# Attention layers and a gated RWKV-convolution layer over 512 tokens

A Trainium2 kernel in Tile, and a series of changes to it. Each change is traced through the code, then its result is given.

The kernel runs attention layers and then a layer that joins an RWKV recurrence with a depthwise convolution, over 512 tokens of width 1024. In that last layer `drive` walks a list of projection units and, between their steps, advances five generators: `chains`, `outs`, `solves`, `posts` and `ends`. `pair_out` makes the Gram products and token-major tiles of a head pair, `solve` inverts the triangular blocks of a group of two pairs, `chain` carries the state through eight 64-token chunks, and `post` normalises and gates. PE instructions keep the order in which `drive` issues them, Python counters such as `outs_done`, with the times that the generators yield, decide that order, and the tile framework derives the semaphores from the accesses. PSUM is handed out one bank per tile by role, with `ps`, `po`, `ca` and `cb` in this layer; a bank number below is the index given to `bank`.

## The inputs

The reference program's inputs, by name, type and shape:

~~~text
x: float32 [1, 512, 1024]
mem: float32 [1, 256, 1024]
w_in_a: float32 [1, 1024, 1536]
sink_a: float32 [1, 12]
w_in_b: float32 [1, 1024, 2560]
rpb_b: float32 [1, 12, 15, 31]
t5_table: float32 [32, 12]
w_mem_kv: float32 [2, 1024, 512]
w_out: float32 [2, 1024, 1024]
w_gu: float32 [2, 1024, 5632]
w_down: float32 [2, 2816, 1024]
norm_mix_pre: float32 [2, 1024]
norm_mix_post: float32 [2, 1024]
norm_mem: float32 [2, 1024]
norm_ffn_pre: float32 [2, 1024]
norm_ffn_post: float32 [2, 1024]
pre_mix_norm_2: float32 [1, 1024]
post_mix_norm_2: float32 [1, 1024]
pre_ffn_norm_2: float32 [1, 1024]
post_ffn_norm_2: float32 [1, 1024]
w_in_2: float32 [1, 1024, 7168]
mu_rkv_2: float32 [1, 3, 1024]
mu_wag_2: float32 [1, 3, 1024]
decay_w0_2: float32 [1, 1024]
decay_w1_2: float32 [1, 1024, 64]
decay_w2_2: float32 [1, 64, 1024]
a_0_2: float32 [1, 1024]
a_1_2: float32 [1, 1024, 64]
a_2_2: float32 [1, 64, 1024]
g_1_2: float32 [1, 1024, 128]
g_2_2: float32 [1, 128, 1024]
vres_mu_2: float32 [0, 1024]
vres_0_2: float32 [0, 1024]
vres_1_2: float32 [0, 1024, 32]
vres_2_2: float32 [0, 32, 1024]
k_k_2: float32 [1, 1024]
k_a_2: float32 [1, 1024]
r_k_2: float32 [1, 16, 64]
gn_w_2: float32 [1, 1024]
gn_b_2: float32 [1, 1024]
w_rwkv_out_2: float32 [1, 1024, 1024]
conv_dw_2: float32 [1, 31, 1024]
conv_b_2: float32 [1, 1024]
conv_ln_w_2: float32 [1, 1024]
conv_ln_b_2: float32 [1, 1024]
w_conv_out_2: float32 [1, 1024, 1024]
w_out_2: float32 [1, 1024, 1024]
ffn_w_gate_2: float32 [1, 1024, 2816]
ffn_w_up_2: float32 [1, 1024, 2816]
ffn_w_down_2: float32 [1, 2816, 1024]
~~~

## The kernel

This version passes the check below. Parts that the changes do not touch are left out, as marked.

~~~python
import itertools
import math
from contextlib import ExitStack
from functools import partial
import numpy as np
import concourse.bass as bass
import concourse.tile as tile
from concourse import mybir
from concourse.masks import make_identity
from concourse._compat import with_exitstack
F32 = mybir.dt.float32
F32R = mybir.dt.float32r
BF16 = mybir.dt.bfloat16
AF = mybir.ActivationFunctionType
ALU = mybir.AluOpType
AX = mybir.AxisListType
PSUM = bass.MemoryType.PSUM
DRAM = bass.MemoryType.DRAM
P = 128
T = 512
D = 1024
KD = D // P
NB = T // P
FF = 2816
KF = FF // P
HD = 64
NEG = -1e30
EPS = 1e-6
# ... lines 29 to 71 left out
def tile_two_blocks(ctx: ExitStack, tc: tile.TileContext, A, out):
    nc = tc.nc
    const = ctx.enter_context(tc.tile_pool(name="const", bufs=1))
    dram = ctx.enter_context(tc.tile_pool(name="dram", bufs=1, space=DRAM))
    st = ctx.enter_context(tc.tile_pool(name="st", bufs=4))
    big = ctx.enter_context(tc.tile_pool(name="big", bufs=1))
    psp = ctx.enter_context(tc.tile_pool(name="psp", bufs=1, space=PSUM))
    ident = const.tile([P, P], F32, name="ident")
    make_identity(nc, ident)
    neg_half = const.tile([P, 1], F32, name="neg_half")
    nc.gpsimd.memset(neg_half, -0.5)
    xs = dram.tile([T, D], F32, name="xs")
    xs2 = dram.tile([T, D], F32, name="xs2")
    nbd = dram.tile([3, P, 12, 256], F32, name="nbd")
    st.tile([P, 8], F32, name="pad", bufs=1)
    hT_h = big.tile([P, KD, T], F32R, name="hT_h")
    hT_l = big.tile([P, KD, T], F32R, name="hT_l")
    S = Ctx()
    BANKS = {"ps": [0, 1, 2, 3, 4], "po": [5, 6], "pd": [7]}
    turn = {}
    def bank(i):
        return psp.tile([P, T], F32, tag=f"p{i}", name=f"p{i}")
    def pst(role="ps"):
        turn[role] = turn.get(role, -1) + 1
        return bank(BANKS[role][turn[role] % len(BANKS[role])])
    W = {}
    W.update({n: ctx.enter_context(tc.tile_pool(name="w" + n, bufs=2)) for n in ("raw", "h", "l")})
# ... lines 99 to 101 left out
    def more_weights(es):
        W["more"] = es.enter_context(tc.tile_pool(name="wm", bufs=6))
        es.callback(lambda: W.update(more=None))
    def wpair(a, b):
# ... lines 106 to 110 left out
        return [p_.tile([P, a, b], F32R, tag="w" + n, name="w" + n) for p_, n in zip(pools, "hl")]
    def norm_pools(es, n=2):
        S.gp = es.enter_context(tc.tile_pool(name="gp", bufs=2))
        S.xp = es.enter_context(tc.tile_pool(name="xp", bufs=n))
        S.rows = {"xt": [S.xp], "hn": [S.xp]}
        S.bufs = n
    def row_tile(tag="xt"):
        r = S.rows[tag]
        r.append(r.pop(0))
        return r[0].tile([P, D], F32, tag=tag, name=tag, bufs=S.bufs)
    def wload(src, a, b, views=None, into=None):
        raw = W["raw"].tile([P, a, b], F32, tag="raw", name="raw")
# ... lines 123 to 130 left out
        return h, l
    def wcols(w, k0, nk, c0, nc_):
        return w[k0 * P : (k0 + nk) * P, c0 : c0 + nc_].rearrange("(k p) c -> p k c", p=P)
    def mm3(ps, lh, ll, rh, rl, start, stop):
        nc.tensor.matmul(ps, lhsT=lh, rhs=rh, start=start, stop=False)
        nc.tensor.matmul(ps, lhsT=lh, rhs=rl, start=False, stop=False)
        nc.tensor.matmul(ps, lhsT=ll, rhs=rh, start=False, stop=stop)
    def split(h, l, src, view=None):
        nc.scalar.activation(h, src, AF.Copy)
        nc.vector.tensor_tensor(l, src, h.bitcast(F32), ALU.subtract)
    def gload(g):
        t = S.gp.tile([P, D], F32, tag="g", name="g")
        nc.scalar.dma_start(t, g[None, :].to_broadcast([P, D]))
        return t
    def rstd_of(src):
        junk = S.xp.tile([P, D], BF16, tag="junk", name="junk", bufs=1)
        ss = st.tile([P, 2], F32, tag="ss", name="ss")
# ... lines 148 to 150 left out
        r = st.tile([P, 1], F32, tag="rstd", name="rstd")
# ... lines 152 to 156 left out
        return r
    def norm_T(xt, g, dst, defer=False):
        r = rstd_of([xt])
        hn = row_tile("hn")
# ... lines 161 to 171 left out
    def dst_plain(tb, H=None):
        h, l = H or (hT_h, hT_l)
        def f(j):
            sl = (slice(None), slice(4 * j, 4 * j + 4), slice(tb * P, tb * P + P))
            return [(h[sl], l[sl], lambda a: a.rearrange("p (k t) -> p k t", k=4))]
        return f
    TO_KEYS = ((lambda t: t[:, :384].rearrange("p (t r c) -> p r t c", t=3, c=16),
# ... lines 179 to 181 left out
    FROM_BLOCKS = ((lambda t: t.rearrange("p (r b c) -> p r b c", b=4, c=16),
                    lambda t: t.rearrange("p (b r c) -> p r b c", b=4, c=16)),)
    def rows_keys(t, kt):
        t = t.rearrange("(r w) d -> r w d", w=64)
        if kt == 3:
            return [(0, 64, t[:, 0:8, :]), (64, P, t[:, 56:64, :])]
        return [(0, P, t[:, 8 + 16 * kt : 24 + 16 * kt, :])]
    def rows_plain(t, tb):
        return [(0, P, t[tb * P : (tb + 1) * P, :])]
    def rows_perm(t, b):
        return [(0, P, t.rearrange("(r w) d -> r w d", w=64)[:, 16 * b : 16 * b + 16, :])]
    SQ = nc.gpsimd
# ... lines 194 to 207 left out
    TAIL = 4
    def proj_units(ws, early=False, ps=None):
        ps = ps or [pst() for _ in ws]
        for c in (slice(0, 256), slice(256, T)) if early else (slice(0, T),):
# ... lines 212 to 218 left out
    def ffn(wg, wu, wd, finish, mid=None, order=None):
        with ExitStack() as es:
            ffp = es.enter_context(tc.tile_pool(name="ff", bufs=1))
# ... lines 222 to 224 left out
            fT = ffp.tile([P, KF, T], F32, name="fT")
            for f in range(KF):
# ... lines 227 to 235 left out
                sg = ffp.tile([P, T], F32, tag="sg", name="sg", bufs=2)
# ... lines 237 to 241 left out
            fsp = es.enter_context(tc.tile_pool(name="fs", bufs=TAIL + 1))
            def stat(k):
                fh = fsp.tile([P, T], F32R, tag="fh", name="fh")
                fl = fsp.tile([P, T], F32R, tag="fl", name="fl")
                split(fh, fl, fT[:, k, :])
                return fh, fl
# ... lines 248 to 250 left out
        def step(k, tb, fh, fl, wh, wl):
            for n in range(2):
                mm3(acc[tb][n],
                    fh[:, tb * P : (tb + 1) * P], fl[:, tb * P : (tb + 1) * P],
                    wh[:, 0, n * T : (n + 1) * T], wl[:, 0, n * T : (n + 1) * T],
                    k == 0, k == nk - 1)
# ... lines 257 to 272 left out
    def mem_kv(i, g):
        S.memk = mkv.tile([P, 2, 256], F32, tag="memk", name="memk")
        S.memv = mkv.tile([P, 2, 256], F32, tag="memv", name="memv")
        mT = [wpair(4, 256) for _ in range(2)]
        def mt(k, cols=slice(0, 256)):
            return [t[:, k % 4, cols] for t in mT[k // 4]]
        def dst(mb):
            cols = slice(mb * P, mb * P + P)
            return lambda j: [(*(t[:, :, cols] for t in mT[j]), lambda a: a.rearrange("p (k t) -> p k t", k=4))]
# ... lines 282 to 302 left out
    def col_alt(o, s, lhsT, rhs, start, stop):
        nc.tensor.matmul(o[64 * s : 64 * s + 64], lhsT=lhsT, rhs=rhs, start=start, stop=stop,
                         tile_position=(0, 64 * s))
    halves_ = (slice(0, 64), slice(64, P))
    def split_keys(kd, kl, o):
        for s in range(2):
            for half in halves_:
                nc.scalar.activation(kd[half, s], o[halves_[s]], AF.Copy)
            nc.vector.tensor_tensor(kl[halves_[s]], o[halves_[s]], kd[halves_[s], s].bitcast(F32), ALU.subtract)
    def split_queries(ap, q):
        n = q.shape[1]
        qd = ap.tile([P, 2, n, P], F32R, tag="qd", name="qd", bufs=QD)
# ... lines 315 to 318 left out
    def mem_attention(i, qmT, b, ap):
        nm = st.tile([P, 2, 2], F32, tag="nm", name="nm")
        sm = st.tile([P, 2, 2], F32, tag="sm", name="sm")
        pr = ap.tile([P, 2, 2, 256], F32, tag="pr", name="prm", bufs=2)
# ... lines 323 to 338 left out
        for hp in range(2):
# ... lines 340 to 344 left out
            pt = ap.tile([P, 4, P], F32, tag="ptm", name="ptm", bufs=1)
# ... lines 346 to 352 left out
    def attention(b, grp, ap, nk, score, bias, init, values, wide, extra=None):
        nkt = nk // P
        pr = ap.tile([P, 6, nk], F32, tag="pr", name="pr", bufs=2)
        nm = st.tile([P, 6], F32, tag="nm6", name="nm6")
        sm = st.tile([P, 6], F32, tag="sm6", name="sm6")
# ... lines 358 to 366 left out
        if extra is not None:
            den = st.tile([P, 6], F32, tag="den", name="den", bufs=2)
# ... lines 369 to 377 left out
        for kt in range(nkt):
            for s in range(2):
# ... lines 380 to 382 left out
                pt = ap.tile([P, 384], F32, tag="pt", name="pt", bufs=PT_BUFS)
# ... lines 384 to 417 left out
    PT_BUFS = 4
    QD = 1
    PIPE = None, None
    OR0 = (0, 1, 2),(0, 2, 1)
    OR1 = (0, 1, 2), (0, 1, 2)
    def out_proj(w_res, tb, finish):
# ... lines 424 to 430 left out
        return lambda: finish(ps, tb)
    def v_proj(w, c0, ng, v):
        hl = [[wload(wcols(w, 4 * q, 4, c0 + 256 * g, 256), 4, 256) for q in range(2)] for g in range(ng)]
        for tb in range(NB):
# ... lines 435 to 442 left out
    def proj_T(w, cols, evac):
        for i, c0 in enumerate(cols):
            evac(i, proj_units([wload(wcols(w, 0, KD, c0, P), KD, P)])[0])
    def neighbourhood_bias():
        WP = 497
        nbs = dram.tile([16, 12, WP], F32, name="nbs")
        with tc.tile_pool(name="nb", bufs=1) as np_:
            R = np_.tile([12, 481], F32, name="R")
# ... lines 451 to 454 left out
            mask = np_.tile([P, 3, 2, 16], F32, name="mask")
            nc.scalar.dma_start(mask, A["c_nb_mask"])
            for h0 in range(0, 12, 4):
                raw = np_.tile([P, 4, 264], F32, tag="nraw", name="nraw")
# ... lines 459 to 462 left out
                for j in range(3):
                    var = np_.tile([P, 4, 2, P], F32, tag="nvar", name="nvar")
# ... lines 465 to 477 left out
    VEC = ["mu_r", "mu_k", "mu_v", "mu_w", "mu_a", "mu_g", "decay_w0", "a_0", "k_k", "k_a", "r_k",
           "gn_w", "gn_b", "conv_b", "conv_ln_w", "conv_ln_b"]
    def vectors(prm, dwc, der, blk, tri):
        with tc.tile_pool(name="vr", bufs=1) as vp_:
            vr = vp_.tile([P, P], F32, name="vr")
# ... lines 483 to 491 left out
            d1 = vp_.tile([124, 2, P], F32, name="d1")
# ... lines 493 to 503 left out
    with ExitStack() as es:
        norm_pools(es, 1)
        more_weights(es)
        mkv = es.enter_context(tc.tile_pool(name="mkv", bufs=1))
        g = gload(A["norm_mix_pre"][0])
        with tc.tile_pool(name="x0", bufs=NB, side="right") as x0:
            S.rows["hn"].append(x0)
            for tb in range(NB):
                xt = x0.tile([P, D], F32, tag="xt", name="xt")
# ... lines 513 to 515 left out
        t5d = dram.tile([32, 12, 512], F32, name="t5d")
        with tc.tile_pool(name="t5", bufs=1) as tp:
            oh = tp.tile([32, 512], F32, name="oh")
            nc.scalar.dma_start(oh, A["c_t5_oh"])
            tab = tp.tile([32, 12], F32, name="tab")
            nc.scalar.dma_start(tab, A["t5_table"])
            msk = tp.tile([12, 512], F32, name="msk")
# ... lines 523 to 525 left out
            f = tp.tile([12, 512], F32, name="f")
# ... lines 527 to 531 left out
        with tc.tile_pool(name="a0", bufs=1) as ap:
            qT = ap.tile([P, 6, T], F32, name="qT")
            kd = ap.tile([P, 2, 2, T], F32R, name="kd")
            kl = ap.tile([P, 2, T], F32R, name="kl")
            qmT = ap.tile([P, 2, T], F32, name="qmT")
            v = ap.tile([P, NB, 256], F32, name="v")
            bias = ap.tile([P, 12, 384], F32, name="bias")
            sink = ap.tile([P, 12], F32, name="sink")
            nsink = ap.tile([P, 12], F32, name="nsink")
# ... lines 541 to 547 left out
            def q_view(s):
                return (lambda t: t.rearrange("p k (g s d) -> p k g s d", g=3, s=2)[:, :, :, s],
                        lambda t: t.rearrange("p k (s g d) -> p k g s d", g=3, s=2)[:, :, :, s])
# ... lines 551 to 566 left out
            def wout0(k):
                if k >= 6:
                    return wload(wcols(A["w_out"][0], k, 1, 0, D), 1, D)
                kp, g_ = k // 3, k % 3
                return wload([A["w_out"][0][r : r + HD, :] for r in (384 * kp + HD * g_, 384 * kp + HD * (3 + g_))], 1, D)
# ... lines 572 to 578 left out
            def fin(ps, tb):
                return residual(ps, tb, S.g_post, S.g_next, A["x"][0], rows_plain, rows_plain, dst_plain)
            def head(kp, g_, s):
                return (2 * kp + s) * 3 + g_
            def unit(i, kp):
                lo_, hi_ = max(0, i - 1), min(NB - 1, i + 1)
                nk = (hi_ - lo_ + 1) * P
                off = (lo_ - (i - 1)) * P
                qd = split_queries(ap, qT[:, 3 * kp : 3 * kp + 3, i * P : (i + 1) * P])
                def score(o, g_, s):
                    half, ks = halves_[s], slice(lo_ * P, (hi_ + 1) * P)
                    nc.tensor.matmul(o, lhsT=qd[:, s, g_, :], rhs=kd[:, kp, s, ks], start=True, stop=False)
                    nc.tensor.matmul(o, lhsT=qd[half, s, g_, :], rhs=kl[half, kp, ks], start=False, stop=True)
# ... lines 592 to 603 left out
        def mid0():
            neighbourhood_bias()
            mem_kv(1, gload(A["norm_mem"][1]))
            S.g_post = gload(A["norm_ffn_post"][0])
            S.g_next = gload(A["norm_mix_pre"][1])
# ... lines 609 to 612 left out
        with tc.tile_pool(name="a1", bufs=1) as ap:
            qT = ap.tile([P, 6, T], F32, name="qT1")
            kT = ap.tile([P, 6, T], F32, name="kT1")
            qmT = ap.tile([P, 2, T], F32, name="qmT1")
            v = ap.tile([P, NB, 768], F32, name="v1")
            w = A["w_in_b"][0]
            def q_evac(dst, i, o):
# ... lines 620 to 625 left out
                nc.scalar.activation(d4[:, 3, :, 8:16], edge[:, 1], AF.Copy, scale=0.125)
            def keys_queries(i0):
                proj_T(w, [768 + P * (i0 + i) for i in range(3)], lambda i, o: nc.scalar.activation(kT[:, i0 + i, :], o, AF.Copy))
                proj_T(w, [P * (i0 + i) for i in range(3)], lambda i, o: q_evac(qT, i0 + i, o))
# ... lines 630 to 634 left out
            def rest1():
                keys_queries(3)
                proj_T(w, [2304, 2432], lambda i, o: q_evac(qmT, i, o))
                w_res.extend(wload(wcols(A["w_out"][1], k, 1, 0, D), 1, D) for k in range(KD))
            def fin1(ps, tb):
                return residual(ps, tb, g_post, g_ffn, xs, rows_perm, rows_perm, dst_plain, dest=xs2)
            tiles = {0: (3, 0), 1: (0, 1), 2: (1, 2), 3: (2, 3)}
            def head(q3, g_, s):
                return 2 * (3 * q3 + g_) + s
# ... lines 644 to 654 left out
            def units():
                bias = None
                for b in range(NB):
                    if b != 2:
                        bias = ap.tile([P, 12, 256], F32, tag="nbb", name="nbb")
# ... lines 660 to 668 left out
        pm = ctx.enter_context(tc.tile_pool(name="pm", bufs=1, side="right"))
        prm = pm.tile([P, 16, KD], F32, name="prm")
        dwc = pm.tile([P, 31, KD], F32, name="dwc")
        der = pm.tile([P, 4, KD], F32, name="der")
        blk = pm.tile([P, 2 * P + 35], F32, name="blk")
        tri = pm.tile([P, 65], F32, name="tri")
# ... lines 675 to 678 left out
        V_ = {n: prm[:, i, :] for i, n in enumerate(VEC)}
        lows = ExitStack()
        lo = lows.enter_context(tc.tile_pool(name="lo", bufs=1, side="right")).tile([P, 4, T], F32R, name="lo")
        ws = []
        for maps in (((0, 64, "decay_w1", "mu_w"), (64, 128, "a_1", "mu_a")), ((0, 128, "g_1", "mu_g"),)):
            r1, r1m = (W["raw"].tile([P, KD, P], F32, tag="raw", name=n) for n in ("r1", "r1m"))
            for c0, c1, n, m in maps:
                nc.sync.dma_start(r1[:, :, c0:c1], A[n + "_2"][0].rearrange("(k p) c -> p k c", p=P))
                nc.vector.tensor_tensor(r1m[:, :, c0:c1], r1[:, :, c0:c1],
                                        V_[m][:, :, None].to_broadcast([P, KD, c1 - c0]), ALU.mult)
            nc.vector.tensor_tensor(r1, r1, r1m, ALU.subtract)
            for r in (r1, r1m):
                ws.append([W["more"].tile([P, KD, P], F32R, tag="w" + n, name="w" + n) for n in "hl"])
                split(*ws[-1], r)
        ahead = [wload(wcols(A["w_in_2"][0], 0, KD, i * D, P), KD, P,
                       into=[W[n].tile([P, KD, P], F32R, tag="w" + n, name="w" + n) for n in "hl"]) for i in range(2)]
        ps = [pst(), bank(5), bank(6), pst()]
        proj_units(ws[:3], True, ps[:3])
        proj_units(ws[3:], False, ps[3:])
        for m in range(2):
            zs = row_tile(("xt", "hn")[m])
# ... lines 700 to 708 left out
    CST = math.exp(-0.5)
    NC_ = 8
    C = 64
    w_in = G2("w_in")
    DQ = [nc.gpsimd] * 10 + [nc.sync]
    yd, bvd, gd, cd, ad, zd = ([dram.tile([P, w], F32, name=f"{n}{i}") for i in range(k)]
                               for n, k, w in (("yd", 6, T), ("bvd", KD, T), ("gd", KD, T), ("cd", KD, 30 + T),
                                               ("ad", KD, T), ("zd", 2 * KD, T)))
    abd, ttd = ([dram.tile([64, 32, 32], F32, name=f"{n}{i}") for i in range(2)] for n in ("abd", "ttd"))
    with ExitStack() as es:
        mp = es.enter_context(tc.tile_pool(name="mp", bufs=1))
        cs = es.enter_context(tc.tile_pool(name="cs", bufs=2))
        smask = mp.tile([P, T], BF16, name="smask")
        nc.vector.memset(smask, 1.0)
        nc.vector.memset(smask[:, ::C], 0.0)
        asum = mp.tile([P, T], F32, name="asum")
        two = blk[:, :P:64]
        i32 = blk[:, P + 1 : P + 33]
        centre = blk[:, P + 35 :]
        BANKS.update(ps=[0, 1, 2], po=[3, 4, 5], ca=[6], cb=[7])
        W["sub"] = [nc.vector, nc.gpsimd]
        es2 = ExitStack()
        es2.enter_context(lows)
        el = es2.enter_context(tc.tile_pool(name="el", bufs=1))
        def sums(sq, rhs, eps, op, expand, scale=1.0):
            ps = pst("po")
            for tb in range(NB):
                nc.tensor.matmul(ps[:, 2 * tb : 2 * tb + 2], lhsT=sq[:, tb * P : (tb + 1) * P], rhs=rhs,
                                 start=tb == 0, stop=tb == NB - 1)
            r = cs.tile([P, 8], F32, tag="r8", name="r8")
# ... lines 739 to 742 left out
        def per_token(expand):
            ps = pst("po")
            for tb in range(NB):
                nc.tensor.transpose(ps[:, tb * P : (tb + 1) * P], expand[:, tb * P : (tb + 1) * P], ident)
            return ps
        def big_tile(tag, shape, dt=F32):
            return mp.tile(shape, dt, tag=tag, name=tag)
        def et(tag, n=T, bufs=1):
            return el.tile([P, n], F32, tag=tag, name=tag, bufs=bufs)
        def group_tiles(g):
            q = g % 2
            G = Ctx()
            X_ = big_tile(f"X{q}", [P, 2, NC_, 2, P])
            G.X = lambda i: X_[:, i]
            G.SV, G.BKT = (big_tile(f"{n}{q}", [P, 2, NC_, 2, C]) for n in ("SV", "BKT"))
            ra = big_tile(f"RA{q}", [P, 2, 2, NC_, C])
            G.RB, G.AB = ra[:, 0], ra[:, 1]
            G.D2 = cs.tile([P, 2, NC_], F32, tag=f"D2{q}", name="D2", bufs=1)
            return G
        def chunks(t):
            return t.rearrange("p (c t) -> p c t", t=C)
# ... lines 764 to 778 left out
        def pair_in(j):
            R = pairs[j] = Ctx()
            def one(v):
                return V_[v][:, j : j + 1]
            def proj(i):
                def load():
                    return ahead.pop(0) if ahead else wload(wcols(w_in, 0, KD, i * D + j * P, P), KD, P)
# ... lines 786 to 797 left out
            def load():
                fs = slice(j * P, (j + 1) * P)
                raw, h, l = (el.tile([P, 2, P], dt, tag="low" + n, name="low" + n)
# ... lines 801 to 806 left out
            def run(hl):
# ... lines 808 to 819 left out
                gt = cs.tile([P, T], F32, tag="cc", name="gt", bufs=CCB)
# ... lines 821 to 825 left out
        def conv_in(f):
            R = Ctx()
            def load(i):
                return lambda: wload(wcols(w_in, 0, KD, (3 + i) * D + f * P, P), KD, P)
            def gate_(hl):
                ps = yield from dense(hl)
                R.c = cs.tile([P, 30 + T], F32, tag="cc", name="cc", bufs=CCB)
                nc.gpsimd.memset(R.c[:, :30], 0.0)
                nc.scalar.activation(R.c[:, 30:], ps, AF.Sigmoid)
                yield
# ... lines 836 to 842 left out
        def gate(i, f):
            def run(hl):
                ps = yield from dense(hl)
                sgm = cs.tile([P, T], F32, tag="cc", name="zsg", bufs=CCB)
# ... lines 847 to 850 left out
        def pair_out(j, G):
            R = pairs[j]
            rkv, ls, a = R.rkv, R.ls, R.a
            jj, X, SV, BKT, RB, AB, D2 = j % 2, G.X, G.SV, G.BKT, G.RB, G.AB, G.D2
            def one(v):
                return V_[v][:, j : j + 1]
            r, kx, v = (rkv[:, C + i * T : C + (i + 1) * T] for i in range(3))
            def to_tokens(par, w0, n):
                pt = pst("po")
                for w in range(n):
                    s0 = C + 2 * C * (w0 + w) - C * par
                    nc.tensor.transpose(pt[:, w * P : (w + 1) * P], rkv[:, s0 : s0 + P], ident)
                ptw = pt.rearrange("p (w x) -> p w x", x=P)
                for half in range(2):
                    hs = slice(64 * half, 64 * half + 64)
                    for i in range(3):
                        ws = [w for w in range(n) if 8 * i <= 2 * (w0 + w) + half - par < 8 * i + 8]
                        if ws:
                            s = half if i == 0 else 1 - half
                            c0 = 2 * (w0 + ws[0]) + half - par - 8 * i
                            view = (BKT if i < 2 else SV)[hs, jj, c0 : c0 + 2 * len(ws) - 1 : 2, s, :]
                            nc.scalar.activation(view, ptw[hs, ws[0] : ws[-1] + 1, 64 * s : 64 * s + 64], AF.Copy)
            le = el.tile([P, 2, 520], F32, tag="le", name="le")
            lc = le[:, 0, :T]
            nc.vector.tensor_tensor_scan(lc, smask, ls, 0.0, ALU.mult, ALU.add)
            mid = st.tile([P, NC_], F32, tag="nm6", name="mid")
# ... lines 877 to 883 left out
            dd = st.tile([P, NC_], F32, tag="sm6", name="dd")
# ... lines 885 to 901 left out
            inv = per_token(ex)
            psb = pst("po")
            nc.tensor.matmul(psb, lhsT=blk[:, :P], rhs=bon, start=True, stop=True)
            nc.vector.scalar_tensor_tensor(kx, kx, one("k_k"), inv, ALU.mult, ALU.mult)
            Xj = X(jj)
# ... lines 907 to 909 left out
            bk = el.tile([P, NC_, 3, C], F32, tag="bk", name="bk")
# ... lines 911 to 919 left out
            def tri2(half):
                m = tri[half, None, None, 0:C].to_broadcast([64, 4, 2, C])
                return bass.AP(m.tensor, m.offset, [m.ap[0], m.ap[1], [1, 2], m.ap[3]])
            for s in range(2):
                fh = slice(64 * s, 64 * s + 64)
                kh = slice(64 - 64 * s, 128 - 64 * s)
                for c4 in range(0, NC_, 4):
                    pg = pst("po")
                    for c in range(4):
                        nc.tensor.matmul(pg[:, c * P : (c + 1) * P],
                                         lhsT=bk[fh, c4 + c, s : s + 2, :].rearrange("p a t -> p (a t)"),
                                         rhs=Xj[fh, c4 + c, s, :], start=True, stop=True)
                    pgc = pg.rearrange("p (c t) -> p c t", t=P)
                    cc = slice(c4, c4 + 4)
                    nc.vector.tensor_tensor(Xj[kh, cc, s, :].rearrange("p c (a t) -> p c a t", a=2),
                                            pgc[kh].rearrange("p c (a t) -> p c a t", a=2), tri2(kh), ALU.mult)
                    nc.scalar.activation(AB[fh, jj, cc], pgc[fh, :, 0:C], AF.Copy)
                    nc.vector.tensor_tensor(RB[fh, jj, cc], pgc[fh, :, C:], tri[fh, None, 1:].to_broadcast([64, 4, C]),
                                            ALU.mult)
                yield 1.1, 2.0
            R.grams = True
            for w in ((0, 0, 4), (1, 0, 4), (1, 8, 1)):
                to_tokens(*w)
            yield 1.2, 2.0
            to_tokens(0, 4, 4)
            to_tokens(1, 4, 4)
            yield 1.0, 0
        def solve(g, G):
            ABf = G.AB.rearrange("p j c t -> p (j c) t")
            ab, td = abd[g % 2], ttd[g % 2]
            def q32(i):
                return slice(32 * i, 32 * i + 32)
            def d32(t, i):
                return bass.AP(t.tensor, t.offset + 16 * i * 1024, [[32, 32], [1024, 16], [1, 32]])
            def d8(t, r):
                return bass.AP(t.tensor, t.offset + 264 * r, [[1024, 64], [32, 8], [1, 8]])
            def quad(lhsT, rhs, eye=False):
                ps = pst("po")
                if eye:
                    nc.tensor.matmul(ps, lhsT=ident, rhs=i32[:, None, :].to_broadcast([P, 16, 32]), start=True, stop=False)
                for c in range(16):
                    for i in range(4):
                        nc.tensor.matmul(ps[q32(i), q32(c)], lhsT=lhsT(i)[:, c, :], rhs=rhs(i)[:, c, :],
                                         start=not eye, stop=c == 15 or not eye, tile_position=(32 * i, 32 * i))
                return ps.rearrange("p (q t) -> p q t", t=32)
            def s2(n):
                return el.tile([P, 16, 32], F32, tag="s2", name=n, bufs=3)
            def of(t):
                return lambda i: t[q32(i)]
# ... lines 969 to 980 left out
            at, tt = (el.tile([P, 2, 8, 8], F32, tag=n, name=n) for n in ("at", "tt"))
# ... lines 982 to 985 left out
            pr = el.tile([P, 98], F32, tag="pr", name="pr")
# ... lines 987 to 997 left out
            de = s2("de")
            nc.scalar.activation(de, quad(of(e), of(dt), True), AF.Copy)
            yield 1.3, 2.5
            pa, pb = quad(of(de), of(dd)), quad(of(dd), of(de))
# ... lines 1002 to 1005 left out
            de = s2("de")
            nc.scalar.activation(de, quad(lambda i: diag[i], of(dt), True), AF.Copy)
            yield 1.3, 2.5
            pb, pa = quad(of(dd), of(de)), quad(of(de), of(dd))
# ... lines 1010 to 1016 left out
            yield 1.2, 3.0
            ps = pst("po")
            for c in range(16):
                for i in (0, 2):
                    nc.tensor.matmul(ps[q32(i + 1), q32(c)], lhsT=ABf[q32(i), c, 32:64], rhs=ABf[q32(i), c, 0:32],
                                     start=True, stop=True, tile_position=(32 * i, 32 * i + 32))
            for i in (1, 3):
                nc.scalar.activation(rr[q32(i)], ps[q32(i)].rearrange("p (q t) -> p q t", t=32), AF.Copy)
                nc.gpsimd.memset(ABf[q32(i - 1), :, 32:64], 0.0)
            yield 1.2, 2.5
            ps = pst("po")
            for c in range(16):
                for i in (1, 3):
                    nc.tensor.matmul(ps[q32(i), q32(c)], lhsT=dT[q32(i), c, :], rhs=rr[q32(i), c, :],
                                     start=True, stop=True, tile_position=(32 * i, 32 * i))
            for i in (1, 3):
                nc.scalar.activation(ABf[q32(i), :, 0:32], ps[q32(i)].rearrange("p (q t) -> p q t", t=32), AF.Copy)
            yield 1.2, 2.5
            while outs_done < 2 * g + 2:
                yield 0, 0.5
            for n in range(4):
                jj, cc = n // 2, slice(4 * (n % 2), 4 * (n % 2) + 4)
                ps = pst("po").rearrange("p (c i t) -> p c i t", i=2, t=C)
                for c in range(4):
                    for i in range(2):
                        for s in range(2):
                            hs = slice(64 * s, 64 * s + 64)
                            rhs = (G.RB[hs, jj, cc.start + c, :] if i else G.BKT[hs, jj, cc.start + c, s, :])
                            nc.tensor.matmul(ps[hs, c, i], lhsT=G.AB[hs, jj, cc.start + c, :], rhs=rhs,
                                             start=True, stop=True, tile_position=(64 * s, 64 * s))
                for s in range(2):
                    hs = slice(64 * s, 64 * s + 64)
                    nc.scalar.activation(G.BKT[hs, jj, cc, s, :], ps[hs, :, 0], AF.Copy)
                nc.vector.tensor_copy(G.RB[:, jj, cc, :], ps[:, :, 1])
            yield 3.4, 2.5
        def chain(G):
            X, SV, BKT, RB, D2 = G.X, G.SV, G.BKT, G.RB, G.D2
            for s in range(2):
                nc.gpsimd.memset(SV[64 * s : 64 * s + 64, :, 0, s, :], 0.0)
            hs = (slice(0, 64), slice(64, 128))
            yield 0, 0.5
            for c in range(NC_):
                ps = pst("ca")
                pw, pS = (ps[:, 128 * i : 128 * i + 128].rearrange("p (j v) -> p j v", v=C) for i in range(2))
                py = pst("cb")[:, 0:128].rearrange("p (j v) -> p j v", v=C)
                for j in range(2):
                    for s in range(2):
                        nc.tensor.matmul(pw[hs[s], j], lhsT=X(j)[:, c, s, 0:C], rhs=SV[:, j, c, s, :],
                                         start=True, stop=True, tile_position=(0, 64 * s))
                for j in range(2):
                    for s in range(2):
                        nc.tensor.matmul(py[hs[s], j], lhsT=SV[:, j, c, s, :], rhs=X(j)[:, c, s, C:],
                                         start=j == 0, stop=False, tile_position=(0, 64 * s))
                if c < NC_ - 1:
                    ds_ = cs.tile([P, 2, C], F32, tag="ds", name="ds", bufs=1)
                    for s in range(2):
                        nc.gpsimd.tensor_tensor(ds_[hs[s]], SV[hs[s], :, c, s, :],
                                                D2[hs[s], :, c, None].to_broadcast([64, 2, C]), ALU.mult)
                nc.scalar.activation(SV[hs[0], :, c, 0, :], pw[hs[0]], AF.Copy)
                nc.vector.tensor_copy(SV[hs[1], :, c, 1, :], pw[hs[1]])
                yield 0.85, CHAIN_LAT
                if c < NC_ - 1:
                    for j in range(2):
                        for s in range(2):
                            nc.tensor.matmul(pS[hs[s], j], lhsT=BKT[:, j, c, s, :], rhs=SV[:, j, c, s, :],
                                             start=True, stop=True, tile_position=(0, 64 * s))
                    for s in range(2):
                        nc.vector.tensor_tensor(SV[hs[s], :, c + 1, s, :], pS[hs[s]], ds_[hs[s]], ALU.add)
                for j in range(2):
                    for s in range(2):
                        nc.tensor.matmul(py[hs[s], j], lhsT=SV[hs[s], j, c, s, :], rhs=RB[hs[s], j, c, :],
                                         start=False, stop=j == 1, tile_position=(64 * s, 64 * s))
                nc.scalar.activation(RB[:, :, c, :], py, AF.Copy)
                yield 0.95, CHAIN_LAT
        def post(g, G, dst=None):
            ys = [G.RB[:, jj].rearrange("p c t -> p (c t)") for jj in range(2)]
            sq = [G.X(0)[:, 4 * jj : 4 * jj + 2].rearrange("p c a t -> p (c a t)") for jj in range(2)]
            bv, gt = ([G.X(1)[:, 4 * jj + i : 4 * jj + i + 2].rearrange("p c a t -> p (c a t)") for jj in range(2)] for i in (0, 2))
            for jj, y in enumerate(ys):
                nc.sync.dma_start(bv[jj], bvd[2 * g + jj])
                nc.sync.dma_start(gt[jj], gd[2 * g + jj])
                ps = pst("po")
                nc.tensor.matmul(ps, lhsT=centre, rhs=y, start=True, stop=True)
                nc.scalar.activation(sq[jj], ps, AF.Square)
                nc.scalar.activation(y, ps, AF.Copy)
            yield 1.1, 3.0
            for jj in range(2):
                sums(sq[jj], two, 64 * 64e-5, ALU.add, sq[jj], scale=8.0)
            yield 1.1, 7.0
            for jj, y in enumerate(ys):
                j = 2 * g + jj
                nc.vector.tensor_tensor(y, y, per_token(sq[jj]), ALU.mult)
                nc.scalar.activation(y, y, AF.Identity, scale=V_["gn_w"][:, j : j + 1], bias=V_["gn_b"][:, j : j + 1])
                nc.vector.tensor_tensor(y, y, bv[jj], ALU.add)
                nc.vector.tensor_tensor(y, y, gt[jj], ALU.mult)
                if dst is None:
                    DQ[6].dma_start(yd[j], y)
                else:
                    split(dst[0](j), dst[1](j), y)
            yield 1.1, 0
        def conv():
            for f in range(KD):
                while f >= len(convs):
                    yield 0, 1.0
                c = cs.tile([P, 30 + T], F32, tag="c", name="c", bufs=1)
                nc.sync.dma_start(c, cd[f])
                acc = cs.tile([P, T], F32, tag="acc", name="acc", bufs=1)
# ... lines 1124 to 1134 left out
        def cat(*tiles):
            return lambda k: tiles[k // 4][:, k % 4, :]
        def halves(a, b):
            return cat(*(big_tile(n, [P, 4, T], F32R) for n in (a, b)))
        def layer_norm():
            L.oneD = oneD = lnp.tile([P, P], F32, name="oneD")
            nc.vector.memset(oneD, 1.0 / D)
            yield 0, 3.0
            ps = pst("po")
            nc.tensor.matmul(ps, lhsT=oneD, rhs=asum, start=True, stop=True)
            mean = asum
            nc.scalar.activation(mean, ps, AF.Copy)
            xc = cat(big_tile("RA0", [P, 4, T]), lnp.tile([P, 4, T], F32, name="xc1"))
            for f in range(KD):
                nc.sync.dma_start(xc(f), ad[f])
                nc.vector.tensor_tensor(xc(f), xc(f), mean, ALU.subtract)
                sq = lnp.tile([P, T], F32, tag="lx" if f else "ssum", name="sq")
                nc.scalar.activation(sq, xc(f), AF.Square)
                if f:
                    nc.vector.tensor_tensor(ssum, ssum, sq, ALU.add)
                else:
                    ssum = sq
            yield 0.6, 14.0
            sums(ssum, oneD[:, 0:2], 1e-5, ALU.add, asum)
            yield 0.6, 6.0
            rs = per_token(asum)
            for f in range(KD):
                x_ = xc(f)
                nc.vector.tensor_tensor(x_, x_, rs, ALU.mult)
                nc.scalar.activation(x_, x_, AF.Silu, scale=V_["conv_ln_w"][:, f : f + 1],
                                     bias=V_["conv_ln_b"][:, f : f + 1])
                split(L.ct_h(f), L.ct_l(f), x_)
            yield 0.7, 8.0
        def zload(i, f):
            z = lnp.tile([P, T], F32, tag="z", name="z", bufs=2)
            nc.sync.dma_start(z, zd[8 * i + f])
            return z
        def conv_map(f):
            def run(hl):
# ... lines 1174 to 1178 left out
                yield
            return [(lambda: wload(wcols(G2("w_conv_out"), 0, KD, f * P, P), KD, P), run, lambda: ln_done and posts_done == 4)]
        def rwkv_map(f):
            def run(hl):
# ... lines 1183 to 1189 left out
                m = lnp.tile([P, T], F32, tag="yv", name="m", bufs=2)
# ... lines 1191 to 1193 left out
                yield
            return [(lambda: wload(wcols(G2("w_rwkv_out"), 0, KD, f * P, P), KD, P), run, lambda: posts_done == 4)]
        CCB, SOLVE_LAT, CHAIN_LAT, TAP = 2, 25.0, 1.8, 1.3
        QUANTUM, GAP = 1.85, 1
        L, ready, pairs, groups, convs = Ctx(), {}, {}, {}, []
        outs_done = solves_done = chains_done = posts_done = 0
        ln_done = False
        units = []
        for what in ("i0 i1 c0 i2 c1 i3 c2 c3 i4 c4 i5 c5 i6 c6 i7 c7 "
                     + " ".join(f"g{n}" for n in range(16)) + " " + " ".join(f"m{n}" for n in range(8)) + " "
                     + " ".join(f"w{n}" for n in range(8))).split():
            kind, n = what[0], int(what[1:])
            units += {"i": pair_in, "c": conv_in, "m": conv_map, "w": rwkv_map,
                      "g": lambda n: gate(n // KD, n % KD)}[kind](n)
        nil = el.tile([64, 1024], F32, tag="bk", name="nil")
        nc.gpsimd.memset(nil, 0.0)
        for t in ttd:
            DQ[10].dma_start(t.rearrange("p a b -> p (a b)"), nil)
        def outs():
            nonlocal outs_done
            for j in range(KD):
                while not hasattr(pairs.get(j), "done") or (j % 2 == 0 and posts_done < j // 2 - 1):
                    yield 0, 0.5
                if j % 2 == 0:
                    groups[j // 2] = group_tiles(j // 2)
                yield from pair_out(j, groups[j // 2])
                outs_done += 1
        def solves():
            nonlocal solves_done
            for g in range(4):
                while not hasattr(pairs.get(2 * g + 1), "grams"):
                    yield 0, 0.5
                yield from solve(g, groups[g])
                solves_done += 1
            enter_ln()
        def enter_ln():
            es2.close()
            nonlocal lnp
            lnp = es4.enter_context(tc.tile_pool(name="ln", bufs=1))
            L.ct_h, L.ct_l = (cat(t[:, :4], t[:, 4:]) for t in (lnp.tile([P, KD, T], F32R, name=n) for n in ("ct_h", "ct_l")))
        def chains():
            nonlocal chains_done
            for g in range(4):
                while solves_done < g + 1:
                    yield 0, 0.5
                yield from chain(groups[g])
                chains_done += 1
        def posts():
            nonlocal posts_done
            for g in range(4):
                while chains_done < g + 1:
                    yield 0, 0.5
                yield from post(g, groups[g], (L.yT_h, L.yT_l) if g == 3 else None)
                posts_done += 1
                if g == 2:
                    while lnp is None:
                        yield 0, 0.5
                    yh = big_tile("X0", [P, KD, T], F32R)
                    L.yT_h, L.yT_l = cat(yh[:, :4], yh[:, 4:]), halves("SV0", "BKT0")
                    for f in range(6):
                        yv = lnp.tile([P, T], F32, tag="yv", name="yv", bufs=2)
                        nc.sync.dma_start(yv, yd[f])
                        split(L.yT_h(f), L.yT_l(f), yv)
        def ends():
            nonlocal ln_done
            yield from conv()
            while lnp is None or posts_done < 3:
                yield 0, 0.5
            yield from layer_norm()
            ln_done = True
        lnp, es4 = None, ExitStack()
        def drive():
            now = 0.0
            streams = [[s, 0.0] for s in (chains(), outs(), solves(), posts(), ends())]
            def burst():
                nonlocal now
                for s in list(streams):
                    while s[1] <= now:
                        got = next(s[0], None)
                        if got is None:
                            streams.remove(s)
                            break
                        now += got[0] or 0.0
                        s[1] = (s[1] if got[0] is None else now) + got[1]
                        if got[0]:
                            break
            hl, since, idle = units[0][0](), 0, 0.0
            for i, (_, run, pre) in enumerate(units):
                while pre is not None and not pre():
                    now += 0.5
                    idle += 0.5
                    burst()
                nxt = units[i + 1][0]() if i + 1 < len(units) else None
                for _ in run(hl):
                    now += QUANTUM
                    since += 1
                    if since >= GAP:
                        since = 0
                        burst()
                hl = nxt
            while streams:
                now += 0.5
                burst()
            return now, idle
        with tc.manual_schedule(engines={mybir.EngineType.PE}):
            drive()
        es4.close()
        W["sub"] = [nc.vector]
        with ExitStack() as es3:
# ... lines 1303 to 1305 left out
            rows_proj(KD, G2("w_out"), lambda k: (hT_h[:, k, :], hT_l[:, k, :]),
                      lambda ps, tb: residual(ps, tb, g_post, g_next, xs, rows_plain, rows_plain, dst_plain, dest=xs2),
                      4, ready)
    BANKS["ps"] = [0, 1, 2, 3, 4]
    with ExitStack() as es:
        norm_pools(es)
# ... lines 1312 to 1315 left out
_INS = ['x', 'mem', 'w_in_a', 'sink_a', 'w_in_b', 'rpb_b', 't5_table', 'w_mem_kv', 'w_out', 'w_gu', 'w_down',
# ... lines 1317 to 1321 left out
def kernel(**inputs):
    import concourse.bacc as _bacc
    from concourse.bass_utils import run_bass_kernel_spmd as _run
    nc = _bacc.Bacc("TRN2", target_bir_lowering=False, num_devices=1)
    arrays, args = {}, {}
    host = {name: np.ascontiguousarray(inputs[name]) for name in _INS}
    host.update(_constants())
    for name, a in host.items():
        arrays[f"in_{name}"] = a
        args[name] = nc.dram_tensor(f"in_{name}", a.shape, mybir.dt.from_np(a.dtype), kind="ExternalInput").ap()
    out = nc.dram_tensor("out_x", (1, T, D), F32, kind="ExternalOutput").ap()
# ... lines 1333 to 1337 left out
~~~

## The check

Each version is built for the chip and then run in the instruction-level simulator with its race detector on. The run must end, and the outputs must be finite and agree with the reference within bounds. A version can fail by a data race (a PSUM bank conflict among them), a semaphore race, a deadlock, NaN or inf, wrong values, a read of memory that it has not written, or a refusal by the build. The simulator fills memory that was never written with NaN and refuses most reads of bytes that still belong to an earlier tile. Tile gives a tile its slot at its first write; tiles of one tag take their slots in the order in which the code first writes them, while other ready work may be reordered; a deadlock over slots is found when the kernel is built.

## Change 1, to the kernel above

~~~diff
--- before.py
+++ after.py
@@ -937,7 +937,6 @@
                     nc.vector.tensor_tensor(RB[fh, jj, cc], pgc[fh, :, C:], tri[fh, None, 1:].to_broadcast([64, 4, C]),
                                             ALU.mult)
                 yield 1.1, 2.0
-            R.grams = True
             for w in ((0, 0, 4), (1, 0, 4), (1, 8, 1)):
                 to_tokens(*w)
             yield 1.2, 2.0
@@ -1032,8 +1031,6 @@
             for i in (1, 3):
                 nc.scalar.activation(ABf[q32(i), :, 0:32], ps[q32(i)].rearrange("p (q t) -> p q t", t=32), AF.Copy)
             yield 1.2, 2.5
-            while outs_done < 2 * g + 2:
-                yield 0, 0.5
             for n in range(4):
                 jj, cc = n // 2, slice(4 * (n % 2), 4 * (n % 2) + 4)
                 ps = pst("po").rearrange("p (c i t) -> p c i t", i=2, t=C)
@@ -1221,7 +1218,7 @@
         def solves():
             nonlocal solves_done
             for g in range(4):
-                while not hasattr(pairs.get(2 * g + 1), "grams"):
+                while outs_done < 2 * g + 2:
                     yield 0, 0.5
                 yield from solve(g, groups[g])
                 solves_done += 1
@@ -1262,6 +1259,8 @@
             yield from layer_norm()
             ln_done = True
         lnp, es4 = None, ExitStack()
+        def LOG(t):
+            print("LOG", t)
         def drive():
             now = 0.0
             streams = [[s, 0.0] for s in (chains(), outs(), solves(), posts(), ends())]
@@ -1279,6 +1278,7 @@
                             break
             hl, since, idle = units[0][0](), 0, 0.0
             for i, (_, run, pre) in enumerate(units):
+                LOG(f"{now:.0f} unit {i} outs {outs_done} solves {solves_done} chains {chains_done} posts {posts_done} convs {len(convs)} ln {ln_done} idle {idle:.0f}")
                 while pre is not None and not pre():
                     now += 0.5
                     idle += 0.5
@@ -1296,7 +1296,7 @@
                 burst()
             return now, idle
         with tc.manual_schedule(engines={mybir.EngineType.PE}):
-            drive()
+            print("DRIVE", drive())
         es4.close()
         W["sub"] = [nc.vector]
         with ExitStack() as es3:
~~~

The change drops the `grams` flag and the wait inside `solve`, starts each `solve(g, ...)` only once `outs_done` reaches `2 * g + 2`, and prints progress from `drive`. Two things are to be checked: whether the waits among `outs`, `solves`, `chains` and `posts` form no cycle, and whether both pairs' `AB`, `RB`, `BKT` and `SV` are written before `solve` and `chain` use them.

`outs` waits at even `j` while `posts_done < j // 2 - 1`, `solves` while `outs_done < 2 * g + 2`, `chains` while `solves_done < g + 1`, and `posts` while `chains_done < g + 1`. Pairs 0 to 3 need no post. Pair 4 needs one post and pair 6 needs two, so the pairs of group g wait on no post later than that of group g - 2. `posts` raises `posts_done` to 3 before it waits for `lnp`, and `enter_ln` sets `lnp` after `solve(3, ...)`, which needs eight pairs and so two posts. Every wait points to an earlier group or stage, and no cycle exists.

`outs_done += 1` stands after `yield from pair_out(j, groups[j // 2])`. At `2 * g + 2` both generators are exhausted: `AB` and `RB` are written in the Gram loop, and the `to_tokens` calls into `BKT` and `SV` are issued. `solve` then reads `G.AB` first and `G.BKT` later, and `chain` follows `solves_done`. The wait removed from `solve` tested the same count, now met earlier. The prints only read counters during the build.

Verdict: it passes the check.

Result: the version passed the check.

## Change 2, on top of change 1

~~~diff
--- before.py
+++ after.py
@@ -1069,6 +1069,10 @@
                     for s in range(2):
                         nc.gpsimd.tensor_tensor(ds_[hs[s]], SV[hs[s], :, c, s, :],
                                                 D2[hs[s], :, c, None].to_broadcast([64, 2, C]), ALU.mult)
+                for j in range(2):
+                    for s in range(2):
+                        nc.tensor.matmul(py[hs[s], j], lhsT=SV[:, j, c, s, :], rhs=X(j)[:, c, s, C:],
+                                         start=False, stop=False, tile_position=(0, 64 * s))
                 nc.scalar.activation(SV[hs[0], :, c, 0, :], pw[hs[0]], AF.Copy)
                 nc.vector.tensor_copy(SV[hs[1], :, c, 1, :], pw[hs[1]])
                 yield 0.85, CHAIN_LAT
@@ -1196,7 +1200,7 @@
         outs_done = solves_done = chains_done = posts_done = 0
         ln_done = False
         units = []
-        for what in ("i0 i1 c0 i2 c1 i3 c2 c3 i4 c4 i5 c5 i6 c6 i7 c7 "
+        for what in ("i0 i1 c0 c1 i2 c2 i3 c3 i4 c4 i5 c5 i6 c6 i7 c7 "
                      + " ".join(f"g{n}" for n in range(16)) + " " + " ".join(f"m{n}" for n in range(8)) + " "
                      + " ".join(f"w{n}" for n in range(8))).split():
             kind, n = what[0], int(what[1:])
~~~

The change issues in `chain` a further set of `py` matmuls over `SV` and `X(j)`, before `SV` takes `pw`, and moves unit `c1` ahead of `i2` and `c2` ahead of `i3`. Two things are to be checked: whether `py` sums each required product exactly once per chunk, and whether the reordered units still find free `cc` buffers and their expected weights.

In each chunk `py` lies in bank 7, and four matmuls with `start=j == 0, stop=False` put `SV[:, j, c, s, :]` against `X(j)[:, c, s, C:]` into `py[hs[s], j]`. The two at `j` = 0 clear the written bits on their 64 partitions, and those at `j` = 1 find clear bits and overwrite. All 128 columns of `py` then have their bits set.

The four added matmuls have the same `lhsT`, `rhs` and output, with `start=False`. Between the two sets only `ds_` is computed, which reads `SV`; the copies of `pw` into `SV` come afterwards. The operands are unchanged and the bits are set, so the same product is added again. `RB[:, :, c, :]` receives twice the `X(j)` term plus the `RB` term in every chunk, the first included, where the value half of `SV` is already filled.

`units +=` takes each unit list whole, `i0` still runs first and empties `ahead`, and `i` and `c` each stay ascending, with `cc` rotating over `CCB` = 2 slots. The order is harmless; the doubled product reaches the output.

Verdict: it gives wrong values.

Result: the version gave wrong values.

~~~text
output 0 (1, 512, 1024): relative error 8.371e-02 (under 2e-2 is asked for); farthest at (0, 172, 61): -1.2863222360610962 for 0.7609258890151978
~~~

## Change 3, on top of change 1

~~~diff
--- before.py
+++ after.py
@@ -725,7 +725,7 @@
         two = blk[:, :P:64]
         i32 = blk[:, P + 1 : P + 33]
         centre = blk[:, P + 35 :]
-        BANKS.update(ps=[0, 1, 2], po=[3, 4, 5], ca=[6], cb=[7])
+        BANKS.update(ps=[0, 1, 2], po=[3, 4, 5, 6], cc=[7])
         W["sub"] = [nc.vector, nc.gpsimd]
         es2 = ExitStack()
         es2.enter_context(lows)
@@ -936,13 +936,10 @@
                     nc.scalar.activation(AB[fh, jj, cc], pgc[fh, :, 0:C], AF.Copy)
                     nc.vector.tensor_tensor(RB[fh, jj, cc], pgc[fh, :, C:], tri[fh, None, 1:].to_broadcast([64, 4, C]),
                                             ALU.mult)
-                yield 1.1, 2.0
-            for w in ((0, 0, 4), (1, 0, 4), (1, 8, 1)):
+            yield 2.0, 2.0
+            for w in ((0, 0, 4), (1, 0, 4), (0, 4, 4), (1, 4, 4), (1, 8, 1)):
                 to_tokens(*w)
-            yield 1.2, 2.0
-            to_tokens(0, 4, 4)
-            to_tokens(1, 4, 4)
-            yield 1.0, 0
+            yield 2.0, 0
         def solve(g, G):
             ABf = G.AB.rearrange("p j c t -> p (j c) t")
             ab, td = abd[g % 2], ttd[g % 2]
@@ -1053,38 +1050,41 @@
             hs = (slice(0, 64), slice(64, 128))
             yield 0, 0.5
             for c in range(NC_):
-                ps = pst("ca")
-                pw, pS = (ps[:, 128 * i : 128 * i + 128].rearrange("p (j v) -> p j v", v=C) for i in range(2))
-                py = pst("cb")[:, 0:128].rearrange("p (j v) -> p j v", v=C)
+                ps = pst("cc")
+                pw, py, pS = (ps[:, 128 * i : 128 * i + 128].rearrange("p (j v) -> p j v", v=C) for i in range(3))
                 for j in range(2):
                     for s in range(2):
                         nc.tensor.matmul(pw[hs[s], j], lhsT=X(j)[:, c, s, 0:C], rhs=SV[:, j, c, s, :],
                                          start=True, stop=True, tile_position=(0, 64 * s))
-                for j in range(2):
-                    for s in range(2):
-                        nc.tensor.matmul(py[hs[s], j], lhsT=SV[:, j, c, s, :], rhs=X(j)[:, c, s, C:],
-                                         start=j == 0, stop=False, tile_position=(0, 64 * s))
+                u = cs.tile([P, 2, C], F32, tag="u", name="u")
+                nc.scalar.activation(u[hs[0]], pw[hs[0]], AF.Copy)
+                nc.vector.tensor_copy(u[hs[1]], pw[hs[1]])
                 if c < NC_ - 1:
                     ds_ = cs.tile([P, 2, C], F32, tag="ds", name="ds", bufs=1)
                     for s in range(2):
                         nc.gpsimd.tensor_tensor(ds_[hs[s]], SV[hs[s], :, c, s, :],
                                                 D2[hs[s], :, c, None].to_broadcast([64, 2, C]), ALU.mult)
-                nc.scalar.activation(SV[hs[0], :, c, 0, :], pw[hs[0]], AF.Copy)
-                nc.vector.tensor_copy(SV[hs[1], :, c, 1, :], pw[hs[1]])
-                yield 0.85, CHAIN_LAT
+                yield 0.5, CHAIN_LAT
                 if c < NC_ - 1:
                     for j in range(2):
                         for s in range(2):
-                            nc.tensor.matmul(pS[hs[s], j], lhsT=BKT[:, j, c, s, :], rhs=SV[:, j, c, s, :],
-                                             start=True, stop=True, tile_position=(0, 64 * s))
+                            k = 1 - s
+                            nc.tensor.matmul(pS[hs[s], j], lhsT=BKT[hs[k], j, c, s, :], rhs=SV[hs[k], j, c, s, :],
+                                             start=True, stop=False, tile_position=(64 * k, 64 * s))
+                            nc.tensor.matmul(pS[hs[s], j], lhsT=BKT[hs[s], j, c, s, :], rhs=u[hs[s], j, :],
+                                             start=False, stop=True, tile_position=(64 * s, 64 * s))
                     for s in range(2):
                         nc.vector.tensor_tensor(SV[hs[s], :, c + 1, s, :], pS[hs[s]], ds_[hs[s]], ALU.add)
                 for j in range(2):
                     for s in range(2):
-                        nc.tensor.matmul(py[hs[s], j], lhsT=SV[hs[s], j, c, s, :], rhs=RB[hs[s], j, c, :],
-                                         start=False, stop=j == 1, tile_position=(64 * s, 64 * s))
+                        nc.tensor.matmul(py[hs[s], j], lhsT=u[hs[s], j, :], rhs=RB[hs[s], j, c, :],
+                                         start=j == 0, stop=False, tile_position=(64 * s, 64 * s))
+                for j in range(2):
+                    for s in range(2):
+                        nc.tensor.matmul(py[hs[s], j], lhsT=SV[:, j, c, s, :], rhs=X(j)[:, c, s, C:],
+                                         start=False, stop=j == 1, tile_position=(0, 64 * s))
                 nc.scalar.activation(RB[:, :, c, :], py, AF.Copy)
-                yield 0.95, CHAIN_LAT
+                yield 1.3, CHAIN_LAT
         def post(g, G, dst=None):
             ys = [G.RB[:, jj].rearrange("p c t -> p (c t)") for jj in range(2)]
             sq = [G.X(0)[:, 4 * jj : 4 * jj + 2].rearrange("p c a t -> p (c a t)") for jj in range(2)]
@@ -1196,7 +1196,7 @@
         outs_done = solves_done = chains_done = posts_done = 0
         ln_done = False
         units = []
-        for what in ("i0 i1 c0 i2 c1 i3 c2 c3 i4 c4 i5 c5 i6 c6 i7 c7 "
+        for what in ("i0 i1 c0 c1 i2 c2 i3 c3 i4 c4 i5 c5 i6 c6 i7 c7 "
                      + " ".join(f"g{n}" for n in range(16)) + " " + " ".join(f"m{n}" for n in range(8)) + " "
                      + " ".join(f"w{n}" for n in range(8))).split():
             kind, n = what[0], int(what[1:])
~~~

The change keeps `pw`'s result in a new tile `u`, leaves `SV` unwritten by it, puts `pw`, `py` and `pS` in one bank, and merges yields in `pair_out`. Two things are to be checked: whether the start flags in the `cc` bank preserve every open sum of `pS` and `py`, and whether the split `pS` matmuls pair the right halves of `BKT`, `SV` and `u`.

`pst("cc")` gives bank 7, with `pw` in columns 0-127, `py` in 128-255 and `pS` in 256-383. A start clears written bits, not data, in its bank on the 32-partition quadrants that its matmul writes. The `pw` sums are stopped before `pS` begins. Each `pS` pair opens and closes before the next start on its partitions. `py` opens with `start=j == 0` after the last `pS`, and no start on the same partitions follows until its stop. The flags preserve every sum.

In the `pS` pair `SV[hs[k], j, c, s, :]` with `k = 1 - s` is the value half and `u[hs[s], j, :]` replaces the other; `BKT` is sliced on the same halves, so the algebra is right. At `j` = 0, `s` = 0 the first matmul has position (64, 0) and the second (0, 0). Both are 64x64 tiles writing `pS[hs[0], 0]`, 64 columns wide. The Trainium skill, "PSUM — Partial Sum Buffer", states that different row tiles cannot access one bank at the same time and that software must synchronise them. No wait on the first matmul's completion precedes the second, so the two writes collide in the first chunk.

Verdict: it fails with a data race.

Result: the version failed with a data race.

~~~text
PsumBankConflict: PSUM bank conflict (core 0): PE WRITE(p7_11664) and the earlier PE WRITE(p7_11664) both use PSUM bank 5, partitions 0-31, and nothing orders them: the earlier instruction is PE instruction #7134 and engine PE is only synchronized with PE instructions through #7125. PSUM collision: two Tensor Engine matmuls from different row tiles (stationary operands at SBUF partitions 64 and 0, tiling mode 64x64) write the same PSUM bank quadrant (partitions 0-63 and 0-63) without ordering. The PE array runs different row tiles of one tiling mode concurrently; on trn2 this is NRT error 1004 (PSUM_COLLISION) at 4 or more fp32 columns per matmul and silently wrong sums at 1-2 columns. Order the two with a semaphore wait, or put them on different banks. (neuron-cc's scheduler fences such pairs, in a pass concourse does not run; Tile serializes the accesses to each PSUM bank.)
[cut]
~~~

## Change 4, on top of change 1

~~~diff
--- before.py
+++ after.py
@@ -1069,9 +1069,7 @@
                     for s in range(2):
                         nc.gpsimd.tensor_tensor(ds_[hs[s]], SV[hs[s], :, c, s, :],
                                                 D2[hs[s], :, c, None].to_broadcast([64, 2, C]), ALU.mult)
-                nc.scalar.activation(SV[hs[0], :, c, 0, :], pw[hs[0]], AF.Copy)
-                nc.vector.tensor_copy(SV[hs[1], :, c, 1, :], pw[hs[1]])
-                yield 0.85, CHAIN_LAT
+                yield 0.5, CHAIN_LAT
                 if c < NC_ - 1:
                     for j in range(2):
                         for s in range(2):
@@ -1196,7 +1194,7 @@
         outs_done = solves_done = chains_done = posts_done = 0
         ln_done = False
         units = []
-        for what in ("i0 i1 c0 i2 c1 i3 c2 c3 i4 c4 i5 c5 i6 c6 i7 c7 "
+        for what in ("i0 i1 c0 c1 i2 c2 i3 c3 i4 c4 i5 c5 i6 c6 i7 c7 "
                      + " ".join(f"g{n}" for n in range(16)) + " " + " ".join(f"m{n}" for n in range(8)) + " "
                      + " ".join(f"w{n}" for n in range(8))).split():
             kind, n = what[0], int(what[1:])
~~~

The change removes the two copies of `pw` into `SV` in `chain`, shortens the yield after them, and reorders the early conv and pair units. Two things are to be checked: whether `SV[hs[s], :, c, s, :]` holds the values that the `pS` and `RB` matmuls need, and whether the new unit order keeps `cc` buffers and `convs` consistent with their users.

`SV[hs[s], :, c, s, :]` receives the incoming state: zeros from the `nc.gpsimd.memset` at chunk 0, and `pS[hs[s]]` plus `ds_[hs[s]]` for chunk `c + 1`. In the version it starts from, two copies then replaced that half by `pw` before `pS` and the `RB` matmuls read it. With both removed, four matmuls still compute `pw` and no line reads it.

At chunk 0 the other half of `SV` holds values, so `pw` is a real product, yet `SV[hs[s], j, 0, s, :]` stays zero. `pS` contracts all 128 partitions of `SV` and therefore gets only the value half's share. The `RB` matmul, whose `lhsT` is `SV[hs[s], j, c, s, :]` alone, adds zero to `py`. Chunk 1 takes a wrong state from `pS`, and later chunks put the old state where `pw` belongs.

The unit order keeps `i` and `c` ascending, `conv` waits while `f >= len(convs)`, and `cc` rotates over two slots. Every byte read is written and every group is started, so the loss appears as wrong numbers in `RB`.

Verdict: it gives wrong values.

Result: the version gave wrong values.

~~~text
output 0 (1, 512, 1024): relative error 1.790e-01 (under 2e-2 is asked for); farthest at (0, 257, 871): 3.199638605117798 for -0.7342696189880371
~~~

## Change 5, to the kernel above

~~~diff
--- before.py
+++ after.py
@@ -1063,10 +1063,9 @@
                     for s in range(2):
                         nc.tensor.matmul(pw[hs[s], j], lhsT=X(j)[:, c, s, 0:C], rhs=SV[:, j, c, s, :],
                                          start=True, stop=True, tile_position=(0, 64 * s))
-                for j in range(2):
-                    for s in range(2):
-                        nc.tensor.matmul(py[hs[s], j], lhsT=SV[:, j, c, s, :], rhs=X(j)[:, c, s, C:],
-                                         start=j == 0, stop=False, tile_position=(0, 64 * s))
+                u = cs.tile([P, 2, C], F32, tag="u", name="u")
+                nc.scalar.activation(u[hs[0]], pw[hs[0]], AF.Copy)
+                nc.vector.tensor_copy(u[hs[1]], pw[hs[1]])
                 if c < NC_ - 1:
                     ds_ = cs.tile([P, 2, C], F32, tag="ds", name="ds", bufs=1)
                     for s in range(2):
~~~

The change replaces the first `py` matmuls in `chain`, those over `SV` and `X(j)`, with copies of `pw` into a new tile `u`. Two things are to be checked: whether the first matmul into `py` in each chunk starts from cleared `has_written` bits, and whether `py` holds every product that belongs in the output when it is copied to `RB`.

After the diff the only matmuls into `py` are the four with `rhs=RB[hs[s], j, c, :]`, and they carry `start=False, stop=j == 1`. `py` is `pst("cb")`, bank 7, the single slot of tag `p7`, which `BANKS` lists under `"pd"` for the earlier layers. The starts of `pw` and `pS` are in bank 6 and clear nothing in bank 7. The Trainium skill, "PSUM — Partial Sum Buffer", states that a matmul without the first flag adds where the written bit is set, and that bits stay set until a start covers them.

In the first chunk of group 0 these matmuls therefore take as addend what an earlier `p7` tile left in the bank, bytes that nothing wrote for this `py`. The simulator refuses that read; a chip would add the stale sum where its bits are set. Chunk 1 would in turn add to chunk 0's result.

At the second place, `py` no longer contains `SV` against `X(j)[:, c, s, C:]`, and no line reads `u`. This fault would show only in the final comparison, and the read stops the run before it.

Verdict: it reads memory that it has not written, or goes out of bounds.

Result: the version read memory that it had not written, or went out of bounds.

~~~text
RuntimeError: Attempt to read data for psum tensor p7_11647 (id: 537) accessed memory that's potentially conflicting with
  - p7_8494 (line 93, id: 432)
~~~

## Change 6, on top of change 1

~~~diff
--- before.py
+++ after.py
@@ -936,13 +936,10 @@
                     nc.scalar.activation(AB[fh, jj, cc], pgc[fh, :, 0:C], AF.Copy)
                     nc.vector.tensor_tensor(RB[fh, jj, cc], pgc[fh, :, C:], tri[fh, None, 1:].to_broadcast([64, 4, C]),
                                             ALU.mult)
-                yield 1.1, 2.0
-            for w in ((0, 0, 4), (1, 0, 4), (1, 8, 1)):
+            yield 2.0, 2.0
+            for w in ((0, 0, 4), (1, 0, 4), (0, 4, 4), (1, 4, 4), (1, 8, 1)):
                 to_tokens(*w)
-            yield 1.2, 2.0
-            to_tokens(0, 4, 4)
-            to_tokens(1, 4, 4)
-            yield 1.0, 0
+            yield 2.0, 0
         def solve(g, G):
             ABf = G.AB.rearrange("p j c t -> p (j c) t")
             ab, td = abd[g % 2], ttd[g % 2]
@@ -1196,7 +1193,7 @@
         outs_done = solves_done = chains_done = posts_done = 0
         ln_done = False
         units = []
-        for what in ("i0 i1 c0 i2 c1 i3 c2 c3 i4 c4 i5 c5 i6 c6 i7 c7 "
+        for what in ("i0 i1 c0 c1 i2 c2 i3 c3 i4 c4 i5 c5 i6 c6 i7 c7 "
                      + " ".join(f"g{n}" for n in range(16)) + " " + " ".join(f"m{n}" for n in range(8)) + " "
                      + " ".join(f"w{n}" for n in range(8))).split():
             kind, n = what[0], int(what[1:])
~~~

The change merges the yields of `pair_out`, so the Gram products run in one burst and the five closing `to_tokens` calls in another, and reorders the early conv and pair units. Two things are to be checked: whether each `po` bank can be released by its readers before its next use in the longer bursts, and whether the new unit order leaves `cc` buffers free when `conv_in` needs them.

`po` has banks 3, 4 and 5 with one slot each. The Gram burst takes four `pg` tiles, two values of `s` by two of `c4`, so the fourth returns to the first one's bank. The first tile's readers, two `nc.vector.tensor_tensor` and one `nc.scalar.activation`, are issued before the fourth is written and need no later PE instruction. One of them writes `Xj[kh, cc, s, :]` while the matmuls read `Xj[fh, c4 + c, s, :]`, the opposite half. The second burst takes five `pt` tiles, read only by copies into `BKT` and `SV` that need no later PE instruction. PE waits for those releases, every wait points backward, and the same five `to_tokens` calls are made, in another order that changes none of their views.

Tag `cc` has `CCB` = 2 slots, taken by `gt`, `R.c` and `zsg` in written order. `units +=` adds each conv as one block, and `drive` exhausts one `run(hl)` before the next. `conv` reloads `cd[f]` into tag `c`, so a late `conv` holds no `cc` slot. `i` and `c` each stay ascending, so `pairs` and `convs` fill in the order their waiters expect.

Verdict: it passes the check.

Result: the version passed the check.
